# A change to a kernel

A Trainium2 kernel in raw Bass. Each change is traced through the code before it is run; then its result is given, and at the end why.

## The inputs

From the reference program:

~~~python
D_MODEL = 1024
BATCH = 1
SEQ = 1024
DEPTH = 1
MIX_WIDTH = D_MODEL
GLA_WIDTH = MIX_WIDTH // 2
POOL_WIDTH = MIX_WIDTH - GLA_WIDTH
GLA_HEADS = 4
GLA_DV = GLA_WIDTH // GLA_HEADS
GLA_DK = GLA_DV // 2
GLA_KEY_WIDTH = GLA_HEADS * GLA_DK
GLA_GATE_RANK = 16
GLA_TAU = 16.0
GLA_CHUNK = 64
POOL_WINDOWS = (2, 4, 8, 16)
POOL_GROUPS = len(POOL_WINDOWS)
POOL_GROUP_WIDTH = POOL_WIDTH // POOL_GROUPS
PEER_HEADS = 8
PEER_NKEYS = 128
PEER_EXPERTS = PEER_NKEYS * PEER_NKEYS
PEER_QDIM = 256
PEER_HALF = PEER_QDIM // 2
PEER_TOPK = 16
PEER_TOKEN_BLOCK = 128
N_MOD = 6
EPS = 1e-6
IN_SIZES = (GLA_KEY_WIDTH, GLA_KEY_WIDTH, GLA_WIDTH, GLA_WIDTH, GLA_GATE_RANK, GLA_GATE_RANK, POOL_WIDTH)
IN_COLS = sum(IN_SIZES)
IN_SPLITS = tuple(int(s) for s in np.cumsum(IN_SIZES)[:-1])
kernel_name = "hybrid_gla_pool_peer_encoder_layer"
_drawn_inputs = setup_inputs
def setup_inputs(seed: int = 0) -> dict:
    key = jax.random.key(seed)
    ks = jax.random.split(key, 24)
    L, D = DEPTH, D_MODEL
    f32 = jnp.float32
    def nrm(k, shape, scale):
        return jax.random.normal(k, shape, f32) * scale
    def gain(k, shape):
        return 1.0 + 0.01 * jax.random.normal(k, shape, f32)
    return {
        "x": jax.random.normal(ks[0], (BATCH, SEQ, D), f32),
        "c": jax.random.normal(ks[1], (BATCH, D), f32),
        "w_mod": nrm(ks[2], (L, D, N_MOD * D), 0.5 * D ** -0.5),
        "b_mod": nrm(ks[3], (L, N_MOD * D), 0.01),
        "g_pre_mix": gain(ks[4], (L, D)),
        "g_post_mix": gain(ks[5], (L, D)),
        "w_in": nrm(ks[6], (L, D, IN_COLS), D ** -0.5),
        "w_alpha_f": nrm(ks[7], (L, GLA_GATE_RANK, GLA_KEY_WIDTH), GLA_GATE_RANK ** -0.5),
        "b_alpha_f": nrm(ks[8], (L, GLA_KEY_WIDTH), 0.01),
        "w_alpha_b": nrm(ks[9], (L, GLA_GATE_RANK, GLA_KEY_WIDTH), GLA_GATE_RANK ** -0.5),
        "b_alpha_b": nrm(ks[10], (L, GLA_KEY_WIDTH), 0.01),
        "g_gla_head": gain(ks[11], (L, GLA_WIDTH)),
        "w_pool": nrm(ks[12], (L, POOL_GROUPS, POOL_GROUP_WIDTH, POOL_GROUP_WIDTH), POOL_GROUP_WIDTH ** -0.5),
        "pool_scale": gain(ks[13], (L, POOL_WIDTH)),
        "w_out": nrm(ks[14], (L, MIX_WIDTH, D), MIX_WIDTH ** -0.5),
        "g_pre_ffn": gain(ks[15], (L, D)),
        "g_post_ffn": gain(ks[16], (L, D)),
        "w_peer_q": nrm(ks[17], (L, D, PEER_HEADS * PEER_QDIM), D ** -0.5),
        "peer_sub_keys": nrm(ks[18], (L, PEER_HEADS, 2, PEER_NKEYS, PEER_HALF), PEER_HALF ** -0.5),
        "peer_u": nrm(ks[19], (L, PEER_EXPERTS, D), D ** -0.5),
        "peer_v": nrm(ks[20], (L, PEER_EXPERTS, D), PEER_HEADS ** -0.5),
    }
def setup_inputs(seed=0):
    import zlib
    import numpy as np
    out = dict(_drawn_inputs(seed))
    spreads = {}
    factors = {'g_pre_mix': 2.835,
     'g_post_mix': 3.119,
     'b_alpha_f': 7.443,
     'b_alpha_b': 6.528,
     'g_gla_head': 4.303,
     'pool_scale': 3.539,
     'g_post_ffn': 8.0}
    for name, (base, spread) in spreads.items():
        noise = np.random.default_rng([zlib.crc32(name.encode()), seed]).standard_normal(out[name].shape)
        drawn = base * np.exp(spread * noise) if base else spread * noise
        out[name] = jnp.asarray(drawn.astype(out[name].dtype))
    for name, factor in factors.items():
        out[name] = (out[name] * factor).astype(out[name].dtype)
    return out
~~~

## The kernel

This version passes the check below. Parts that the changes do not touch are left out, as marked.

~~~python
from contextlib import ExitStack
import numpy as np
import concourse.bass as bass
from concourse import mybir
F32 = mybir.dt.float32
F32R = mybir.dt.float32r
U32 = mybir.dt.uint32
ALU = mybir.AluOpType
ACT = mybir.ActivationFunctionType
AX = mybir.AxisListType.X
P = 128
D = 1024
S = 1024
KC = D // P
TT = S // P
HALF = 512
N_MOD = 6
EPS = 1e-6
GLA_HEADS, GLA_DK, GLA_DV = 4, 64, 128
PAIRS = GLA_HEADS // 2
CHUNK = 64
NCHUNK = S // CHUNK
TAU = 16.0
RANK = 16
WINDOWS = (2, 4, 8, 16)
PAD = WINDOWS[-1] // 2
HEADS, NKEYS, TOPK = 8, 128, 16
QTILES = 2 * HEADS
LOWEST = -3.0e38
N = NKEYS
CHOSEN = HEADS * TOPK
# ... lines 32 to 39 left out
RAWS, SPLITS, GELUS, ACTS, ROWS = 4, 3, 3, 4, 7
TURN = 8
# ... lines 42 to 52 left out
BATCH = 8
GTOK = 2 * BATCH
GROUP = 8
GATE_BATCHES = P // BATCH
# ... lines 57 to 60 left out
DENSE_FROM = GATES_FROM + GATES_EVERY * (DENSE * GATE_STEPS - 1) + 3
DENSE_ORDER = (2, 3, 0, 1)
ROWS_FROM, PICKS = 134, 4
VECS = [("b_mod", N_MOD * KC), ("g_pre_mix", KC), ("g_post_mix", KC), ("b_alpha_f", PAIRS),
        ("b_alpha_b", PAIRS), ("g_gla_head", GLA_HEADS), ("pool_scale", 4), ("g_pre_ffn", KC), ("g_post_ffn", KC)]
VCOL = {}
for _name, _n in VECS:
    VCOL[_name] = (sum(n for _, n in VCOL.values()), _n)
# ... lines 69 to 76 stand in the diff
def split_hi(act, hi, raw):
# ... lines 78 to 85 stand in the diff
                cols = slice(half * HALF, (half + 1) * HALF)
                done = pe.matmul(acc[:, cols], w, a[:, k, cols], start=first, stop=last)
    return done
class Layer:
    def __init__(self, nc, t_in, out):
        self.nc, self.i, self.out = nc, t_in, out
def layer(nc, t_in, out):
    g = Layer(nc, t_in, out)
    with ExitStack() as ctx:
        def sem(name):
            return ctx.enter_context(nc.semaphore(name))
        def small(name, shape, dt=F32):
            return ctx.enter_context(nc.sbuf_tensor(name, shape, dt))
        g.sem = sem
# ... lines 100 to 103 left out
        g.gate_d = nc.dram_tensor("gate_d", (DTOK // GTOK, P, NKEYS, GTOK), F32, kind="Internal").ap()
        g.consts = small("consts", [P, 4 * P])
        g.ident, g.iota = g.consts[:, 0:P], g.consts[:, P:2 * P]
        g.mask_f, g.mask_b = g.consts[:, 2 * P:3 * P], g.consts[:, 3 * P:4 * P]
        g.vecs = small("vecs", [P, NVEC])
        g.vec = lambda name: g.vecs[:, VCOL[name][0]:VCOL[name][0] + VCOL[name][1]]
        g.mod = small("mod", [P, N_MOD * KC])
        g.scale1 = small("scale1", [P, KC])
# ... lines 112 to 115 left out
        g.rstd = small("rstd", [P, 4 * TT])
        g.eps = small("eps", [P, 1])
# ... lines 118 to 121 left out
        g.at = lambda name, kb, shape, dt=F32: nc.alloc_sbuf_tensor_at(name, shape, dt, offset=base + int(kb * 1024))
        g.a_hi = g.at("a_hi", 128, [P, KC, S], F32R)
        g.a_lo = g.at("a_lo", 160, [P, KC, S], F32R)
        modulation(g)
        projections(g)
        g.early.close()
        attention(g)
        with nc.psum_tensor("mix0", [P, D], F32) as mix0, nc.psum_tensor("mix1", [P, D], F32) as mix1:
# ... lines 130 to 164 stand in the diff
    g.early = ExitStack()
    g.early_sems = []
    def sem(name):
        g.early_sems.append(g.early.enter_context(nc.semaphore(name)))
# ... lines 169 to 199 stand in the diff
            act.activation(g.silu_row[:], g.silu_row[:], ACT.Silu).then_inc(silu_ready, 1)
            for t in range(TT):
                act.wait_ge(x_in[t], 16)
                if t:
                    act.wait_ge(ssq_ready, t)
                act.activation(junk[:], x[:, t, :], ACT.Square, accum_out=g.ssq[:, t:t + 1]).then_inc(ssq_ready, 1)
# ... lines 206 to 247 stand in the diff
    nc, i, sem = g.nc, g.i, g.sem
    g.z = g.at("z", 0, [P, QKRP, S])
    za = g.at("za", 48, [P, S])
    g.prefix = [g.at(f"prefix{d}", 52 + 8 * d, [P, PAIRS, S]) for d in range(2)]
    g.v = [g.at(f"v{t}", kb, [P, GLA_HEADS * GLA_DV]) for t, kb in enumerate((48, 50, 68, 70, 72, 74, 124, 126))]
    soft = g.z[:, 8:8 + PAIRS, :]
    reset = g.z[:, QKRP - 1, :]
    w_alpha = g.at("w_alpha", 194, [P, GLA_HEADS * GLA_DK])
    g.gamma = g.at("gamma", 195, [P, 2, PAIRS, NCHUNK])
    reset_in, w_alpha_in = sem("reset_in"), sem("w_alpha_in")
    logits, logit_out, exp_ready, ln_ready, scan_ready = (sem(n) for n in (
        "logits", "logit_out", "exp_ready", "ln_ready", "scan_ready"))
# ... lines 260 to 266 stand in the diff
    win = [g.at(f"win{n}", 76 + 4.125 * n, [P, width]) for n in range(2)]
    pooled = g.at("pooled", 84.25, [P, S])
    w_pool = g.at("w_pool", 88.25, [P, 4, P])
    edges = g.at("edges", 90.25, [P, 4, 2 * PAD])
    edge_tmp = g.at("edge_tmp", 90.5, [P, 2 * PAD])
    pool_in, silu_done, pooled_ready, pool_mm, pool_out = (sem(n) for n in (
        "pool_in", "silu_r", "pooled_ready", "pool_mm", "pool_out"))
    POOL_AT = {2: 0, 4: 1, 6: 2}
# ... lines 275 to 288 stand in the diff
        @block.sync
        def _(sp):
# ... lines 291 to 309 stand in the diff
        @block.scalar
        def _(act):
            def split(n):
                act.wait_ge(raw_in[n % 2], (n // 2 + 1) * 16)
                split_hi(act, w_hi[n % 2][:], raw[n % 2][:]).then_inc(hi_ready, 1)
            def evacuate(n):
                act.wait_ge(tile_done, n + 1)
                scale = GLA_DK ** -0.5 if n in QUERY_TILES else 1.0
                act.activation(z_of(n), acc[n % 2][:], ACT.Copy, scale=scale).then_inc(tile_out, 1)
            def exponential(d):
# ... lines 320 to 324 left out
                act.activation(flat(soft), flat(soft), ACT.Exp, scale=-1.0).then_inc(exp_ready, 1)
            def logarithm(d):
                act.wait_ge(exp_ready, 2 * d + 2)
                act.activation(flat(soft), flat(soft), ACT.Ln, bias=1.0).then_inc(ln_ready, 1)
            for n in range(QKRP - 1):
# ... lines 330 to 333 left out
                if n in EXP_AT:
                    exponential(EXP_AT.index(n))
                if n - 1 in EXP_AT:
                    logarithm(EXP_AT.index(n - 1))
            for n in range(VP):
                m = QKRP + 1 + n
                act.wait_ge(raw_in[m % 2], (m // 2 + 1) * 16)
                split_hi(act, piece(wv_hi, n), raw[m % 2][:]).then_inc(hi_ready, 1)
            evacuate(QKRP - 1)
            evacuate(QKRP)
            act.wait_ge(tile_out, QKRP)
            act.activation(g.z[:, 4:8, :], g.z[:, 4:8, :], ACT.Silu).then_inc(silu_done, 1)
            def pool_group_out(n):
                act.wait_ge(pool_mm, n + 1)
                act.activation(g.z[:, 8 + n, :], acc[0][:], ACT.Copy, scale=g.vec("pool_scale")[:, n:n + 1])\
                   .then_inc(pool_out, 1)
            for t in range(TT):
                if t in POOL_AT:
                    pool_group_out(POOL_AT[t])
                act.wait_ge(v_done, t + 1)
                act.activation(g.v[t][:], acc[1][:, (t % 2) * HALF:(t % 2 + 1) * HALF], ACT.Copy).then_inc(v_out, 1)
            pool_group_out(3)
        @block.vector
        def _(dve):
            def split(n):
                dve.wait_ge(hi_ready, n + 1)
# ... lines 360 to 367 stand in the diff
                dve.wait_ge(logits, d * PAIRS + pair + 1)
                dve.tensor_scalar(g.prefix[d][:, pair, :], lps[:], bias[:, pair:pair + 1], None, ALU.add).then_inc(logit_out, 1)
            def scan(d):
                dve.wait_ge(ln_ready, d + 1)
                dve.wait_ge(logit_out, (d + 1) * PAIRS)
                la = flat(g.prefix[d][:])
                dve.scalar_tensor_tensor(la, la, 0.0, flat(soft), ALU.min, ALU.subtract)
                dve.wait_ge(reset_in, 16)
                dve.drain()
                for pair in range(PAIRS):
                    row = g.prefix[d][:, pair, :]
# ... lines 379 to 392 stand in the diff
                m = QKRP + 1 + n
                dve.wait_ge(hi_ready, m + 1)
                split_lo(dve, piece(wv_lo, n), raw[m % 2][:], piece(wv_hi, n)).then_inc(lo_ready, 1)
            rest = slice(MOD_FIRST, MOD_TILES)
            dve.tensor_tensor(g.mod[:, rest], g.mod[:, rest], g.vec("b_mod")[:, rest], ALU.add)
            dve.drain()
            dve.scalar_tensor_tensor(g.scale2[:], g.mod[:, 4 * KC:5 * KC], 1.0, g.vec("g_pre_ffn"), ALU.add, ALU.mult)
            dve.tensor_tensor(g.gate_cols[:, 0:KC], g.mod[:, 2 * KC:3 * KC], g.vec("g_post_mix"), ALU.mult)
            dve.tensor_tensor(g.gate_cols[:, KC:], g.mod[:, 5 * KC:6 * KC], g.vec("g_post_ffn"), ALU.mult)
            dve.drain()
            half = KC // 2
            def gate_row(n):
# ... lines 405 to 407 left out
                dve.tensor_copy(g.gate_rows[:, n // 2, n % 2 * HALF:(n % 2 + 1) * HALF], rows[:]).then_inc(rows_ready, 1)
            def pool_group(n, w):
                p = g.z[:, 8 + n, :]
                dve.drain()
                dve.tensor_copy(win[0][:, PAD:PAD + S], p)
                src, dst, m, lo, hi = win[0], win[1], 1, 0, width
                while m < w:
                    left, right = (1, 0) if m == 1 else (m // 2, m // 2)
                    lo, hi = lo + left, hi - right
                    dve.drain()
                    dve.tensor_tensor(dst[:, lo:hi], src[:, lo - left:hi - left], src[:, lo + right:hi + right], ALU.add)
                    src, dst, m = dst, src, 2 * m
                if n:
                    dve.wait_ge(pool_mm, n)
                dve.drain()
# ... lines 423 to 428 left out
                dve.drain()
# ... lines 430 to 433 left out
                if n < 3:
                    dve.drain()
                    dve.memset(win[0][:, 0:PAD], 0.0)
                    dve.memset(win[0][:, PAD + S:width], 0.0)
            dve.wait_ge(tile_done, QKRP + 1)
            dve.wait_ge(tile_out, QKRP + 1)
# ... lines 440 to 448 left out
        def _(pe):
            def make_rows(n):
# ... lines 451 to 453 left out
                for k in range(KC // 2):
                    last = pe.matmul(rows[:, k * P:(k + 1) * P], spread[:, k, :], g.ident, start=True, stop=True)
                last.then_inc(rows_ps, 1)
            def pool_product(n):
# ... lines 458 to 460 left out
                else:
                    pe.wait_ge(tile_out, QKRP + 1)
                for half in range(2):
                    cols = slice(half * HALF, (half + 1) * HALF)
                    last = pe.matmul(acc[0][:, cols], w_pool[:, n, :], pooled[:, cols], start=True, stop=True)
                last.then_inc(pool_mm, 1)
            def logit(d, pair):
                if d == 0 and pair == 0:
                    pe.wait_ge(w_alpha_in, 16)
                    pe.wait_ge(tile_out, 1)
                else:
                    pe.wait_ge(logit_out, d * PAIRS + pair)
                rows = slice(64 * d, 64 * d + RANK)
                for half in range(2):
                    cols = slice(half * HALF, (half + 1) * HALF)
                    last = pe.matmul(lps[:, cols], w_alpha[rows, pair * P:(pair + 1) * P], za[rows, cols], start=True, stop=True)
# ... lines 477 to 483 stand in the diff
            pe.wait_ge(tile_out, QKRP)
            for t in range(TT):
                if t >= 2:
                    pe.wait_ge(v_out, t - 1)
                if t in POOL_AT:
                    pool_product(POOL_AT[t])
                if t in ROWS_AT:
                    make_rows(ROWS_AT[t])
                dst = acc[1][:, (t % 2) * HALF:(t % 2 + 1) * HALF]
                for k in range(KC):
                    ah, al = g.a_hi[:, k, t * P:(t + 1) * P], g.a_lo[:, k, t * P:(t + 1) * P]
# ... lines 495 to 500 left out
def attention(g):
    nc, i, sem = g.nc, g.i, g.sem
# ... lines 503 to 505 left out
    back = g.at("back", 76, [P, PAIRS, S])
    e_end = [g.at(f"e_end{d}", 84 + 8 * d, [P, PAIRS, S]) for d in range(2)]
# ... lines 508 to 518 left out
    chunks = lambda a, pair: a[:, pair, :].rearrange("p (n c) -> p n c", c=CHUNK)
# ... lines 520 to 530 left out
    with ExitStack() as banks:
# ... lines 532 to 536 left out
        block = banks.enter_context(nc.Block())
# ... lines 538 to 546 left out
        def _(pe):
# ... lines 548 to 556 left out
            for n in range(steps):
                if n >= 2:
                    pe.wait_ge(upd_done, n - 1)
                for d in range(2):
                    c = chunk_at(d, n)
                    rows = slice(CHUNK * (c % 2), CHUNK * (c % 2) + CHUNK)
# ... lines 563 to 583 left out
            for m in range(TT * PAIRS):
# ... lines 585 to 596 left out
                for d in range(2):
                    for half in range(2):
                        c = 2 * t + half
                        rows = slice(CHUNK * half, CHUNK * (half + 1))
# ... lines 601 to 607 left out
        def _(dve):
# ... lines 609 to 619 left out
            for d in range(2):
                dve.wait_ge(end_exp, d + 1)
                dve.tensor_tensor(flat(g.k_end[d]), keys, flat(e_end[d]), ALU.mult).then_inc(k_end_done, 1)
# ... lines 623 to 626 left out
            dve.drain()
            for n in range(steps):
# ... lines 629 to 636 left out
                dve.drain()
            def invert(t):
                dve.wait_ge(o_root, t + 1)
                cols = slice(t * GLA_HEADS, (t + 1) * GLA_HEADS)
                dve.reciprocal(g.rstd[:, cols], g.rstd[:, cols]).then_inc(o_rstd, 1)
            for m in range(TT * PAIRS):
# ... lines 643 to 645 left out
                for d, mask in ((0, g.mask_f), (1, g.mask_b)):
                    if d:
                        dve.drain()
# ... lines 649 to 653 left out
        def _(pool):
# ... lines 655 to 657 left out
            for d in range(2):
                pool.wait_ge(q_exp, d + 1)
                pool.tensor_tensor(flat(g.q_dec[d]), queries, flat(e_q), ALU.mult).then_inc(queries_done, 1)
                pool.wait_ge(inv_exp, d + 1)
                pool.tensor_tensor(flat(g.k_inv[d]), keys, flat(e_inv[d]), ALU.mult).then_inc(keys_done, 1)
        @block.scalar
        def _(act):
# ... lines 665 to 668 left out
            act.activation(flat(e_q), flat(prefix[0]), ACT.Exp, scale=1.0 / TAU).then_inc(q_exp, 1)
            act.wait_ge(tail_ready, 1)
            act.activation(flat(e_end[0]), flat(e_end[0]), ACT.Exp, scale=1.0 / TAU).then_inc(end_exp, 1)
            for pair in range(PAIRS):
                last = act.activation(chunks(e_end[1], pair)[:, :, 1:], chunks(prefix[1], pair)[:, :, :CHUNK - 1], ACT.Exp,
                                      scale=1.0 / TAU)
            last.then_inc(end_exp, 1)
            act.activation(flat(e_inv[0]), flat(prefix[0]), ACT.Exp, scale=-1.0 / TAU).then_inc(inv_exp, 1)
            act.wait_ge(back_ready, 1)
            act.wait_ge(inv_exp, 1)
            for n, (d, pair, q) in enumerate(groups):
                act.wait_ge(kt_ps, n + 1)
                act.activation(k_tok[d][:, 4 * q:4 * q + 4, pair * P:(pair + 1) * P], tr[n % 2], ACT.Copy).then_inc(kt_out, 1)
            act.wait_ge(queries_done, 1)
            act.activation(flat(e_q), flat(back), ACT.Exp, scale=1.0 / TAU).then_inc(q_exp, 1)
            act.wait_ge(q_exp, 2)
            act.activation(flat(back), flat(back), ACT.Exp, scale=-1.0 / TAU).then_inc(inv_exp, 1)
            for t in range(TT):
# ... lines 687 to 695 left out
                act.activation(g.rstd[:, cols], g.ssq[:, cols], ACT.Sqrt, scale=1.0 / GLA_DV, bias=g.eps[:]).then_inc(o_root, 1)
# ... lines 697 to 704 left out
def mix_out(g):
    nc, i, sem = g.nc, g.i, g.sem
# ... lines 707 to 710 left out
    raw, wo_in = g.wo_raw, g.wo_in
    xn = [g.at(f"xn{s}", 4 * s, [P, D]) for s in range(2)]
# ... lines 713 to 715 left out
    hf = [g.at(f"hf_e{s}", 24 + 4 * s, [P, KC, P]) for s in range(2)]
# ... lines 717 to 720 left out
        sem(n) for n in ("wo_hi_r", "wo_lo_r", "ot_ps", "mf_ready", "m_hi_r", "pooled_lo", "heads_lo", "mixed"))
    mix_root, x1_ready, x1_root, xn_done, xt_ps, hf_ready, a_hi_ready, a_ready = (sem(n) for n in (
        "mix_root", "x1_ready", "x1_root", "xn_done", "xt_ps", "hf_ready", "a_hi_ready", "a_ready"))
    act_self = sem("act_self_e")
    with ExitStack() as banks:
        otp = [banks.enter_context(nc.psum_tensor(f"otp{n}", [P, KC, P], F32)) for n in range(2)]
        mps = g.mps
        block = banks.enter_context(nc.Block())
        flat = lambda a: a[:].rearrange("p a b -> p (a b)")
        @block.sync
        def _(sp):
            for n in range(WO_AHEAD, KC):
                if n >= WO_SLOTS:
                    sp.wait_ge(wo_lo_ready, n - WO_SLOTS + 1)
                sp.dma_start(raw[n][:], i["w_out"][:, MIX_ORDER[n], :]).then_inc(wo_in[n], 16)
# ... lines 736 to 753 left out
        def _(pool):
            for n in range(KC - GLA_HEADS):
                k = MIX_ORDER[n]
                pool.wait_ge(m_hi_ready, n + 1)
                split_lo(pool, m_lo[:, k, :], g.z[:, 4 + k, :], m_hi[:, k, :]).then_inc(pooled_lo, 1)
        @block.scalar
        def _(act):
            for n, k in enumerate(MIX_ORDER):
# ... lines 762 to 764 left out
                split_hi(act, wo_hi[:, n, :], raw[n][:]).then_inc(wo_hi_ready, 1)
                if k < GLA_HEADS:
                    act.wait_ge(mf_ready, k + 1)
                split_hi(act, m_hi[:, k, :], mf[k][:] if k < GLA_HEADS else g.z[:, 4 + k, :]).then_inc(m_hi_ready, 1)
            def modulate(t):
# ... lines 770 to 772 left out
                for k in range(KC):
                    last = act.activation(hf[t % 2][:, k, :], otp[t % 2][:, k, :], ACT.Identity,
                                          bias=g.mod[:, 3 * KC + k:3 * KC + k + 1], scale=g.scale2[:, k:k + 1])
                last.then_inc(hf_ready, 1)
                act.wait_ge(hf_ready, t + 1)
                split_hi(act, g.a_hi[:, :, t * P:(t + 1) * P], hf[t % 2][:]).then_inc(a_hi_ready, 1)
            for t in range(TT):
# ... lines 780 to 782 left out
                act.activation(g.rstd[:, 2 * t:2 * t + 1], g.ssq[:, 2 * t:2 * t + 1], ACT.Sqrt, scale=1.0 / D,
                               bias=g.eps[:]).then_inc(mix_root, 1)
# ... lines 785 to 787 left out
                act.activation(g.rstd[:, 2 * t + 1:2 * t + 2], g.ssq[:, 2 * t + 1:2 * t + 2], ACT.Sqrt, scale=1.0 / D,
                               bias=g.eps[:]).then_inc(x1_root, 1)
# ... lines 790 to 795 left out
        def _(dve):
            def split_wo(n):
                dve.wait_ge(wo_hi_ready, n + 1)
                split_lo(dve, wo_lo[:, n, :], raw[n][:], wo_hi[:, n, :]).then_inc(wo_lo_ready, 1)
            for k in range(GLA_HEADS):
                split_wo(k)
                dve.wait_ge(ot_ps, k + 1)
                dve.scalar_tensor_tensor(mf[k][:], flat(otp[k % 2]), g.vec("g_gla_head")[:, k:k + 1], g.z[:, 4 + k, :],
                                         ALU.mult, ALU.mult).then_inc(mf_ready, 1)
            for k in range(GLA_HEADS):
# ... lines 806 to 808 left out
                split_lo(dve, m_lo[:, k, :], mf[k][:], m_hi[:, k, :]).then_inc(heads_lo, 1)
            def modulated(t):
                dve.wait_ge(a_hi_ready, t + 1)
                cols = slice(t * P, (t + 1) * P)
                split_lo(dve, g.a_lo[:, :, cols], hf[t % 2][:], g.a_hi[:, :, cols]).then_inc(a_ready, 1)
            for t in range(TT):
                dve.wait_ge(mix_root, t + 1)
                dve.reciprocal(g.rstd[:, 2 * t:2 * t + 1], g.rstd[:, 2 * t:2 * t + 1])
                dve.drain()
                dve.scalar_tensor_tensor(junk_v[:], mps[t % 2][:], g.rstd[:, 2 * t:2 * t + 1], g.gate_rows[:, 0, :],
                                         ALU.mult, ALU.mult)
                dve.drain()
                dve.wait_ge(xt_in[t % 2], 16 * (t // 2 + 1))
                dve.tensor_tensor(xt[t % 2][:], xt[t % 2][:], junk_v[:], ALU.add).then_inc(x1_ready, 1)
                dve.wait_ge(x1_root, t + 1)
                dve.reciprocal(g.rstd[:, 2 * t + 1:2 * t + 2], g.rstd[:, 2 * t + 1:2 * t + 2])
                dve.drain()
# ... lines 826 to 835 left out
        def _(pe):
# ... lines 837 to 850 left out
            def transpose_xn(t):
                pe.wait_ge(xn_done, t + 1)
                if t >= 2:
                    pe.wait_ge(hf_ready, t - 1)
# ... lines 855 to 889 left out
def split_query(g, act, s):
    act.wait_ge(g.wq_in[s], 16)
    split_hi(act, g.wq_hi[s][:], g.wq_raw[s][:]).then_inc(g.wq_hi_ready, 1)
def split_query_lo(g, dve, s):
    dve.wait_ge(g.wq_hi_ready, s + 1)
    split_lo(dve, g.wq_lo[s][:], g.wq_raw[s][:], g.wq_hi[s][:]).then_inc(g.wq_lo_ready, 1)
# ... lines 896 to 905 left out
def topk_stage(g, dve, stage, scores, tops_out, chosen_out, read_all, done):
# ... lines 907 to 910 left out
    dve.drain()
# ... lines 912 to 962 left out
    else:
        dve.tensor_reduce(chosen_out, match, AX, ALU.add).then_inc(done, 1)
# ... lines 965 to 974 left out
def shift_topk(g, dve, gates, tops, n):
    dve.drain()
    dve.tensor_tensor(gates, tops, tops[:, :, 0:1].to_broadcast([P, n, TOPK]), ALU.subtract).then_inc(g.shifted, 1)
def norm_topk(g, dve, gates, n, turn):
    norm = g.norm[:, 0:n]
    dve.wait_ge(g.exps, turn + 1)
    dve.tensor_reduce(norm, gates, AX, ALU.add)
    dve.drain()
    dve.reciprocal(norm, norm)
    dve.drain()
    return dve.tensor_tensor(gates, gates, norm.unsqueeze(2).to_broadcast([P, n, TOPK]), ALU.mult)
def chosen_rows(g, dve, s, chosen):
    dve.scalar_tensor_tensor(g.eidx[:, s, :].rearrange("p (h k) -> p h k", k=TOPK), chosen[:, :, :, 1], float(NKEYS),
                             chosen[:, :, :, 0], ALU.mult, ALU.add)
    dve.drain()
    return dve.tensor_scalar(g.aidx[:, s, :], g.eidx[:, s, :], float((EARLY if s < EARLY else LATE) * P),
                             g.token_col[:, s:s + 1], ALU.mult, ALU.add)
def token_numbers(g, dve):
    dve.scalar_tensor_tensor(g.match[:].rearrange("p a b -> p (a b)")[:, 0:P], g.ident, 1.0, g.iota, ALU.mult, ALU.mult,
                             accum_out=g.token_col[:, 0:1])
    dve.drain()
# ... lines 996 to 998 left out
    x, at = divmod(m - TOPK_FROM, TOPK_PERIOD)
# ... lines 1000 to 1004 left out
    x, at = divmod(step, GATE_STEPS)
# ... lines 1006 to 1011 left out
def gate_buffer(b):
    block = b // 2
# ... lines 1014 to 1026 left out
def rows_by(m):
    if m < ROWS_FROM:
        return 0
    late = 2 * N - 1
    rows = 12 * (min(m, late) - ROWS_FROM + 1) // 5
# ... lines 1032 to 1036 left out
def expert_buffers(g):
    nc, sem = g.nc, g.sem
# ... lines 1039 to 1052 left out
    g.rows = [g.at(f"rows{s}", (0, 4, 8, 12, 16, 20, 24)[s], [P, D]) for s in range(ROWS)]
# ... lines 1054 to 1056 left out
    g.raw = [g.at(f"raw{s}", 54 + 4 * s, [P, D]) for s in range(RAWS)]
# ... lines 1058 to 1083 left out
    g.raw_in = [sem(f"raw_in{s}") for s in range(RAWS)]
    g.hi_ready, g.lo_ready, g.tile_done, g.gelu_done = (sem(n) for n in ("hi_ready", "lo_ready", "tile_done", "gelu_done"))
# ... lines 1086 to 1102 left out
def load_raw(g, sp, m):
    src = g.i["u"][m % N] if m < 2 * N else g.i["v"][m - 2 * N]
    sp.dma_start(g.raw[m % RAWS][:], src).then_inc(g.raw_in[m % RAWS], 16)
# ... lines 1106 to 1113 left out
def split_expert_hi(g, act, m):
    act.wait_ge(g.raw_in[m % RAWS], 16 * (m // RAWS + 1))
    if m >= SPLITS:
        act.wait_ge(g.tile_done, m - SPLITS + 1)
    split_hi(act, g.hi[m % SPLITS][:], g.raw[m % RAWS][:]).then_inc(g.hi_ready, 1)
def split_expert_lo(g, dve, m):
    dve.wait_ge(g.hi_ready, m + 1)
    split_lo(dve, g.lo[m % SPLITS][:], g.raw[m % RAWS][:], g.hi[m % SPLITS][:]).then_inc(g.lo_ready, 1)
def expert_product(g, pe, m, later=0):
    pe.wait_ge(g.lo_ready, m + 1 + later)
# ... lines 1124 to 1127 left out
    acc, w_hi, w_lo = g.mps[m % 2], g.hi[m % SPLITS], g.lo[m % SPLITS]
# ... lines 1129 to 1136 left out
        for w, a, first, last in ((wh, g.a_hi, k == 0, False), (wh, g.a_lo, False, False), (wl, g.a_hi, False, k == KC - 1)):
            for dst, cols in parts:
                done = pe.matmul(dst, w, a[:, k, cols], start=first, stop=last)
    done.then_inc(g.tile_done, 1)
# ... lines 1141 to 1157 left out
def retrieval_scalar(g, act):
    def stage_out(n):
# ... lines 1160 to 1163 left out
        act.activation(g.stage[n % STAGES][:], g.sps[n % 2], ACT.Copy).then_inc(g.s_out, 1)
    for n in range(QTILES):
        act.wait_ge(g.q_done, n + 1)
        act.activation(g.q[n % 2][:], g.mps[n % 2][:], ACT.Copy).then_inc(g.q_out, 1)
        if n + 2 < QTILES:
            act.wait_ge(g.wq_in[n % 2], 16 * (n // 2 + 2))
            split_hi(act, g.wq_hi[n % 2][:], g.wq_raw[n % 2][:]).then_inc(g.wq_hi_ready, 1)
# ... lines 1171 to 1175 left out
def retrieval_vector(g, dve):
    def split(n):
        dve.wait_ge(g.wq_hi_ready, n + 1)
        split_lo(dve, g.wq_lo[n % 2][:], g.wq_raw[n % 2][:], g.wq_hi[n % 2][:]).then_inc(g.wq_lo_ready, 1)
# ... lines 1180 to 1196 left out
def retrieval_tensor(g, pe):
    def product(n, halves=(0, 1)):
        pe.wait_ge(g.wq_lo_ready, n + 1)
        tile_product(pe, g.mps[n % 2], g.wq_hi[n % 2], g.wq_lo[n % 2], g.a_hi, g.a_lo, halves).then_inc(g.q_done, 1)
# ... lines 1201 to 1208 left out
        product(n, halves=(1,))
# ... lines 1210 to 1216 left out
def sweeps_sync(g, sp):
# ... lines 1218 to 1233 left out
    for m in range(2 * N):
        sp.wait_ge(g.lo_ready, m + 1)
        load_raw(g, sp, m + RAWS)
        x, at = topk_turn(m)
# ... lines 1238 to 1242 left out
        if x is not None and batch > 0 and batch % 2 == 1:
            b = x * GATE_BATCHES + batch
            sp.wait_ge(g.gate_out, b + 1)
            block = g.gate_d[b // 2].rearrange("p (k n) t -> p k (n t)", k=KC)
            sp.dma_start(block, g.gate_block[gate_buffer(b)]).then_inc(g.gate_stored[gate_buffer(b)], 16)
# ... lines 1248 to 1261 left out
    for n in range(N):
        m = 2 * N + n
        if m + RAWS < 3 * N:
            sp.wait_ge(g.lo_ready, m + 1)
# ... lines 1266 to 1272 left out
        if n % GROUP == 0 and n // GROUP + 1 < N // GROUP:
            if n == 0:
                sp.wait_ge(g.tile_done, 2 * N)
# ... lines 1276 to 1289 left out
def sweeps_scalar(g, act):
    def exponents(gates, turn):
        act.wait_ge(g.shifted, turn + 1)
        act.activation(gates, gates, ACT.Exp).then_inc(g.exps, 1)
    def gate_evacuation(b):
# ... lines 1295 to 1298 left out
        act.activation(g.gate_columns(b), g.gate_psum(0), ACT.Copy).then_inc(g.gate_high, 1)
    def weigh(b, part):
        act.wait_ge(g.compared, b + 1)
        onehot, first = g.onehot_2[onehot_buffer(b)], b % GATE_BATCHES * BATCH
        gate = (g.gate_hi[:].bitcast(F32), g.slots[:, 2, :])[part]
        for t in range(BATCH):
            last = act.activation(onehot[:, t, part * NKEYS:(part + 1) * NKEYS], onehot[:, t, NKEYS:].bitcast(F32), ACT.Copy,
                                  scale=gate[:, first + t:first + t + 1])
        last.then_inc(g.onehot_ready, 1)
    def activate(m):
        act.wait_ge(g.tile_done, m + 1)
# ... lines 1310 to 1313 left out
        else:
            wide = LATE * P // 2
            act.activation(g.gelu[m % GELUS][:].rearrange("p (a b) -> p a b", b=wide),
                           g.mps[m % 2][:].rearrange("p (a b) -> p a b", b=HALF)[:, :, 0:wide], ACT.Gelu).then_inc(g.gelu_done, 1)
# ... lines 1318 to 1343 left out
        x, at = topk_turn(m)
# ... lines 1345 to 1359 left out
def sweeps_vector(g, dve):
# ... lines 1361 to 1368 left out
    def compare(b):
        first = b % GATE_BATCHES * BATCH
# ... lines 1371 to 1374 left out
        for n, rows in enumerate((g.onehot_1[u], g.onehot_2[u][:, :, NKEYS:])):
# ... lines 1376 to 1383 left out
        x, at = topk_turn(m)
# ... lines 1385 to 1415 left out
    def add_row(e):
        turn, col = divmod(e, TURN)
# ... lines 1418 to 1493 left out
def sweeps_gpsimd(g, pool):
    v_table = g.i["v"].rearrange("n p d -> (n p) d")
    act_tables = [a.rearrange("n p s -> (n p s)").unsqueeze(1) for a in (g.act_early, g.act_late)]
    index = lambda a, e: a[:, e // CHOSEN, e % CHOSEN:e % CHOSEN + 1]
# ... lines 1498 to 1500 left out
    def pick_act(e):
        turn = e // TURN
# ... lines 1503 to 1533 left out
        for n, src in enumerate((chosen[:, :, 0], chosen[:, :, 1], g.gates_a[:, x % 2].rearrange("p h k -> p (h k)"))):
# ... lines 1535 to 1589 left out
def experts(g):
    nc = g.nc
    expert_buffers(g)
    with nc.psum_tensor("sps_all", [P, 2, TT, NKEYS], F32) as sps_all, nc.Block() as block:
# ... lines 1594 to 1620 left out
def lay_out(a):
# ... lines 1622 to 1624 left out
    tiles = lambda w, n: f(w.reshape(KC, P, n, P).transpose(2, 1, 0, 3).reshape(n, P, KC * P))
    rows = lambda w: f(w.reshape(-1, P, w.shape[1]).transpose(1, 0, 2))
    w_in = one["w_in"]
    kw, vw = GLA_HEADS * GLA_DK, GLA_HEADS * GLA_DV
    at = np.cumsum([0, kw, kw, vw, vw, RANK, RANK, D - vw])
# ... lines 1630 to 1669 left out
~~~

## The check

Each version is built for the chip and then run in the instruction-level simulator with its race detector on. The run must end, and the outputs must be finite and agree with the reference within bounds. A version can fail by a data race, a semaphore race, a deadlock, NaN or inf, wrong values, a read of memory that it has not written, or a refusal by the build. The simulator fills memory that was never written with NaN and refuses most reads of bytes that still belong to an earlier tile. The race detector takes semaphore waits and drains, with what follows from them, as order. Queue order serves between TensorE's matmuls and transposes, except in the row-tile case below; on another engine it does not order a compute instruction's write after an earlier compute instruction's read, whatever the distance. It also counts as data races, when nothing orders them, two engines on one PSUM bank and 32-partition quadrant, reads included; two matmuls from different row tiles of one tiling mode into one bank and quadrant; and two Pool instructions in which different Q7 cores both read or both write the same 16 partitions, the cores being counted from each operand's start partition. A wait on an engine's compute instruction covers its earlier compute instructions. Most reads of SBUF or PSUM bytes last written under another tensor's name are refused, padding included.

## Change 1, to the kernel above

~~~diff
--- before.py
+++ after.py
@@ -69,8 +69,7 @@
 NVEC = sum(n for _, n in VECS)
 MOD_TILES = N_MOD * KC
 MOD_FIRST = 2 * KC
-MOD_LOAD = 2
-MOD_PER_PAIR = 5
+MOD_AT, MOD_GROUP = (3, 4, 5, 7, 8, 10, 11), 5
 QKRP = 12
 EXP_AT, SCAN_AT, SCANS_BY = (3, 6), (6, 9), 9
 QUERY_TILES = (1, 2)
@@ -78,8 +77,8 @@
     return act.activation(hi, raw, ACT.Copy)
 def split_lo(dve, lo, raw, hi):
     return dve.tensor_tensor(lo, raw, hi.bitcast(F32), ALU.subtract)
-def tile_product(pe, acc, w_hi, w_lo, a_hi, a_lo, halves=(0, 1)):
-    for k in range(KC):
+def tile_product(pe, acc, w_hi, w_lo, a_hi, a_lo, halves=(0, 1), chunks=range(KC)):
+    for k in chunks:
         wh, wl = w_hi[:, k * P:(k + 1) * P], w_lo[:, k * P:(k + 1) * P]
         for w, a, first, last in ((wh, a_hi, k == 0, False), (wh, a_lo, False, False), (wl, a_hi, False, k == KC - 1)):
             for half in halves:
@@ -130,35 +129,12 @@
             g.mps = [mix0, mix1]
             mix_out(g)
             experts(g)
-def modulate_transposed(g, tag, xn, hf, tp, scale, shift, sems, act, dve, pe):
-    s_tp, s_hf, s_hi, s_lo = sems
-    if pe is not None:
-        for k in range(KC):
-            if k >= 2:
-                pe.wait_ge(s_hf, k - 1)
-            for t in range(TT):
-                last = pe.transpose(tp[k % 2][:, t * P:(t + 1) * P], xn[:, t, k * P:(k + 1) * P], g.ident)
-            last.then_inc(s_tp, 1)
-    if act is not None:
-        for k in range(KC):
-            act.wait_ge(s_tp, k + 1)
-            if k >= 2:
-                act.wait_ge(s_lo, k - 1)
-            act.activation(hf[k % 2][:], tp[k % 2][:], ACT.Identity, bias=shift[:, k:k + 1],
-                           scale=scale[:, k:k + 1]).then_inc(s_hf, 1)
-    if dve is not None:
-        for k in range(KC):
-            dve.wait_ge(s_hf, k + 1)
-            dve.tensor_copy(g.a_hi[:, k, :], hf[k % 2][:]).then_inc(s_hi, 1)
-            dve.wait_ge(s_hi, k + 1)
-            split_lo(dve, g.a_lo[:, k, :], hf[k % 2][:], g.a_hi[:, k, :]).then_inc(s_lo, 1)
 def mod_column(g, dve, col, w):
     return dve.scalar_tensor_tensor(w, w, 1.0, g.silu_row[:], ALU.mult, ALU.mult, accum_out=g.mod[:, bass.ds(col, 1)])
 def modulation(g):
     nc, i = g.nc, g.i
-    early = MOD_TILES - MOD_PER_PAIR * QKRP // 2
     x = g.at("x", 0, [P, TT, D])
-    w_mod = g.at("w_mod", 32, [P, early, D])
+    w_mod = [g.at(f"w_mod{k}", kb, [P, 2, D]) for k, kb in enumerate((68, 76, 84, 32, 40, 48, 56, 92))]
     hf = [g.at(f"hf{s}", 104 + 4 * s, [P, S]) for s in range(2)]
     junk = g.at("junk_a", 112, [P, D])
     g.silu_row = g.at("silu_row", 124, [P, D])
@@ -169,31 +145,41 @@
         return g.early_sems[-1]
     consts_in, vecs_in, c_in = sem("consts_in"), sem("vecs_in"), sem("c_in")
     x_in = [sem(f"x_in{t}") for t in range(TT)]
-    w_mod_in = [sem(f"w_mod_in{s}") for s in range(early // MOD_LOAD)]
-    silu_ready, eps_ready, ssq_ready, root_ready, xn_ready = (sem(n) for n in (
-        "silu_ready", "eps_ready", "ssq_ready", "root_ready", "xn_ready"))
-    cols_ready = sem("cols_ready")
+    w_mod_in = [sem(f"w_mod_in{k}") for k in range(KC)]
+    silu_ready, eps_ready, ssq_ready, root_ready, rstd_ready, xn_ready = (sem(n) for n in (
+        "silu_ready", "eps_ready", "ssq_ready", "root_ready", "rstd_ready", "xn_ready"))
+    cols_ready, turned, hf_ready, a_hi_ready, a_lo_ready = (sem(n) for n in (
+        "cols_ready", "turned", "hf_ready", "a_hi_ready", "a_lo_ready"))
     g.w_raw = [g.at(f"w_raw{s}", 68 + 4 * s, [P, D]) for s in range(2)]
     g.w_hi = [g.at(f"w_hi{s}", 76 + 4 * s, [P, D], F32R) for s in range(2)]
     g.w_lo = [g.at(f"w_lo{s}", 84 + 4 * s, [P, D], F32R) for s in range(2)]
     g.w_raw_in = [g.sem(f"w_raw_in{s}") for s in range(2)]
     g.w_hi_ready, g.w_lo_ready = g.sem("w_hi_ready"), g.sem("w_lo_ready")
-    sems = tuple(sem(n) for n in ("tp_a", "hf_a", "hi_a", "lo_a"))
+    g.acc_banks = ExitStack()
+    g.acc = [g.acc_banks.enter_context(nc.psum_tensor(f"acc{n}", [P, S], F32)) for n in range(2)]
     with nc.psum_tensor("tp_a0", [P, S], F32) as tp0, nc.psum_tensor("tp_a1", [P, S], F32) as tp1, nc.Block() as block:
         tp = [tp0, tp1]
         @block.sync
         def _(sp):
+            def load_columns(k):
+                src = i["w_mod"].rearrange("(s n) p d -> n p s d", n=KC)[k, :, 0:2, :]
+                sp.dma_start(w_mod[k][:], src).then_inc(w_mod_in[k], 16)
             sp.dma_start(g.silu_row[:], i["c"].to_broadcast([P, D])).then_inc(c_in, 16)
+            load_columns(0)
             for t in range(TT):
                 sp.dma_start(x[:, t, :], i["x"][t * P:(t + 1) * P, :]).then_inc(x_in[t], 16)
             sp.dma_start(g.vecs[:], i["vecs"]).then_inc(vecs_in, 16)
             sp.dma_start(g.consts[:], i["consts"]).then_inc(consts_in, 16)
-            for s in range(early // MOD_LOAD):
-                tiles = slice(s * MOD_LOAD, (s + 1) * MOD_LOAD)
-                sp.dma_start(w_mod[:, tiles, :], i["w_mod"][tiles].rearrange("n p d -> p n d")).then_inc(w_mod_in[s], 16)
-            sp.wait_ge(cols_ready, 1)
+            load_columns(1)
+            load_columns(2)
             for n in range(2):
+                sp.wait_ge(cols_ready, 1)
                 sp.dma_start(g.w_raw[n][:], weight_tile(i, n)).then_inc(g.w_raw_in[n], 16)
+            for k in range(3, KC):
+                load_columns(k)
+            for n in range(2, 4):
+                sp.wait_ge(g.w_lo_ready, n - 1)
+                sp.dma_start(g.w_raw[n % 2][:], weight_tile(i, n)).then_inc(g.w_raw_in[n % 2], 16)
         @block.scalar
         def _(act):
             act.wait_ge(c_in, 16)
@@ -206,42 +192,86 @@
             act.wait_ge(ssq_ready, TT)
             act.wait_ge(eps_ready, 1)
             act.activation(g.rstd[:, 0:TT], g.ssq[:, 0:TT], ACT.Sqrt, scale=1.0 / D, bias=g.eps[:]).then_inc(root_ready, 1)
-            act.wait_ge(cols_ready, 1)
-            modulate_transposed(g, "a", x, hf, tp, g.scale1, g.mod[:, 0:KC], sems, act, None, None)
-            for n in range(2):
-                act.wait_ge(g.w_raw_in[n], 16)
-                split_hi(act, g.w_hi[n][:], g.w_raw[n][:]).then_inc(g.w_hi_ready, 1)
+            act.wait_ge(rstd_ready, 1)
+            for t in range(TT):
+                last = act.activation(x[:, t, :], x[:, t, :], ACT.Copy, scale=g.rstd[:, t:t + 1])
+            last.then_inc(xn_ready, 1)
+            for k in range(KC):
+                act.wait_ge(turned, k + 1)
+                act.wait_ge(cols_ready, k // 2 + 1)
+                scale, shift = g.scale1[:, k:k + 1], g.mod[:, k:k + 1]
+                act.activation(g.a_hi[:, k, :], tp[k % 2][:], ACT.Identity, bias=shift, scale=scale).then_inc(a_hi_ready, 1)
+                if k >= 2:
+                    act.wait_ge(a_lo_ready, k - 1)
+                act.activation(hf[k % 2][:], tp[k % 2][:], ACT.Identity, bias=shift, scale=scale).then_inc(hf_ready, 1)
+                if k < 2:
+                    act.wait_ge(g.w_raw_in[k], 16)
+                    act.wait_ge(cols_ready, 1)
+                    split_hi(act, g.w_hi[k][:], g.w_raw[k][:]).then_inc(g.w_hi_ready, 1)
         @block.vector
         def _(dve):
-            dve.memset(g.eps[:], EPS).then_inc(eps_ready, 1)
-            dve.wait_ge(root_ready, 1)
-            dve.reciprocal(g.rstd[:, 0:TT], g.rstd[:, 0:TT])
-            dve.drain()
-            for t in range(TT):
-                last = dve.tensor_scalar(x[:, t, :], x[:, t, :], g.rstd[:, t:t + 1], None, ALU.mult)
-            last.then_inc(xn_ready, 1)
-            dve.wait_ge(silu_ready, 1)
-            for n in range(MOD_FIRST):
-                dve.wait_ge(w_mod_in[n // MOD_LOAD], 16)
-                mod_column(g, dve, n, w_mod[:, n, :])
-            dve.wait_ge(vecs_in, 16)
-            dve.drain()
-            dve.tensor_tensor(g.mod[:, 0:MOD_FIRST], g.mod[:, 0:MOD_FIRST], g.vec("b_mod")[:, 0:MOD_FIRST], ALU.add)
-            dve.drain()
-            dve.scalar_tensor_tensor(g.scale1[:], g.mod[:, KC:2 * KC], 1.0, g.vec("g_pre_mix"), ALU.add, ALU.mult)\
-               .then_inc(cols_ready, 1)
-            for n in range(MOD_FIRST, early):
-                dve.wait_ge(w_mod_in[n // MOD_LOAD], 16)
-                mod_column(g, dve, n, w_mod[:, n, :])
-            modulate_transposed(g, "a", x, hf, tp, None, None, sems, None, dve, None)
-            for n in range(2):
+            def columns(k):
+                dve.wait_ge(w_mod_in[k], 16)
+                for s in range(2):
+                    mod_column(g, dve, s * KC + k, w_mod[k][:, s, :])
+            def finish_columns(k):
+                both = lambda a: a[:, 0:2 * KC].rearrange("p (s k) -> p s k", s=2)[:, :, k:k + 2]
+                dve.drain()
+                dve.tensor_tensor(both(g.mod), both(g.mod), both(g.vec("b_mod")), ALU.add)
+                dve.drain()
+                dve.scalar_tensor_tensor(g.scale1[:, k:k + 2], g.mod[:, KC + k:KC + k + 2], 1.0,
+                                         g.vec("g_pre_mix")[:, k:k + 2], ALU.add, ALU.mult).then_inc(cols_ready, 1)
+            def low(k):
+                dve.wait_ge(hf_ready, k + 1)
+                split_lo(dve, g.a_lo[:, k, :], hf[k % 2][:], g.a_hi[:, k, :]).then_inc(a_lo_ready, 1)
+            def weights_low(n):
                 dve.wait_ge(g.w_hi_ready, n + 1)
                 split_lo(dve, g.w_lo[n][:], g.w_raw[n][:], g.w_hi[n][:]).then_inc(g.w_lo_ready, 1)
+            dve.memset(g.eps[:], EPS).then_inc(eps_ready, 1)
+            dve.wait_ge(silu_ready, 1)
+            columns(0)
+            dve.wait_ge(root_ready, 1)
+            dve.reciprocal(g.rstd[:, 0:TT], g.rstd[:, 0:TT]).then_inc(rstd_ready, 1)
+            columns(1)
+            dve.wait_ge(vecs_in, 16)
+            finish_columns(0)
+            columns(2)
+            columns(3)
+            finish_columns(2)
+            low(0)
+            weights_low(0)
+            columns(4)
+            low(1)
+            weights_low(1)
+            columns(5)
+            finish_columns(4)
+            low(2)
+            columns(6)
+            low(3)
+            columns(7)
+            finish_columns(6)
+            for k in range(4, KC):
+                low(k)
         @block.tensor
         def _(pe):
+            def turn(k):
+                if k >= 2:
+                    pe.wait_ge(hf_ready, k - 1)
+                    pe.wait_ge(a_hi_ready, k - 1)
+                for t in range(TT):
+                    last = pe.transpose(tp[k % 2][:, t * P:(t + 1) * P], x[:, t, k * P:(k + 1) * P], g.ident)
+                last.then_inc(turned, 1)
             pe.wait_ge(consts_in, 16)
             pe.wait_ge(xn_ready, 1)
-            modulate_transposed(g, "a", x, hf, tp, None, None, sems, None, None, pe)
+            turn(0)
+            turn(1)
+            for k in range(KC - 1):
+                if k + 2 < KC:
+                    turn(k + 2)
+                pe.wait_ge(a_lo_ready, k + 1)
+                for n in range(2):
+                    pe.wait_ge(g.w_lo_ready, n + 1)
+                    tile_product(pe, g.acc[n], g.w_hi[n], g.w_lo[n], g.a_hi, g.a_lo, chunks=(k,))
 def weight_tile(i, n):
     return i["w_rank"] if n == 0 else i["w_qkrp"][n - 1] if n <= QKRP else i["w_v"][n - QKRP - 1]
 def projections(g):
@@ -260,7 +290,7 @@
     raw, w_hi, w_lo, raw_in, hi_ready, lo_ready = g.w_raw, g.w_hi, g.w_lo, g.w_raw_in, g.w_hi_ready, g.w_lo_ready
     wv_hi = g.at("wv_hi", 92, [P, KC, HALF], F32R)
     wv_lo = g.at("wv_lo", 108, [P, KC, HALF], F32R)
-    w_mod = g.at("w_mod_b", 104, [P, MOD_PER_PAIR, D])
+    w_mod = g.at("w_mod_b", 104, [P, MOD_GROUP, D])
     spread = g.at("spread", 192, [P, KC // 2, P])
     w_mod_in = sem("w_mod_b_in")
     width = S + 2 * PAD
@@ -275,14 +305,13 @@
     ROWS_AT = {4: 0, 6: 1, 7: 2}
     mod_done, spread_ready, rows_ps, rows_ready = (sem(n) for n in (
         "mod_b_done", "spread_ready", "rows_ps", "rows_ready"))
-    early = MOD_TILES - MOD_PER_PAIR * QKRP // 2
     tile_done, tile_out = sem("z_done"), sem("z_out")
     v_done, v_out = sem("v_done"), sem("v_out")
     VP = KC * HALF // D
-    with nc.psum_tensor("acc_b0", [P, S], F32) as acc0, nc.psum_tensor("acc_b1", [P, S], F32) as acc1, \
-            nc.psum_tensor("rows", [P, HALF], F32) as rows, nc.psum_tensor("logit", [P, S], F32) as lps, \
+    mod_group = lambda r: (MOD_FIRST + MOD_GROUP * r, min(MOD_GROUP, MOD_TILES - MOD_FIRST - MOD_GROUP * r))
+    acc = g.acc
+    with g.acc_banks, nc.psum_tensor("rows", [P, HALF], F32) as rows, nc.psum_tensor("logit", [P, S], F32) as lps, \
             nc.Block() as block:
-        acc = [acc0, acc1]
         flat = lambda a: a.rearrange("p a b -> p (a b)")
         z_of = lambda n: za[:] if n == 0 else g.z[:, n - 1, :]
         piece = lambda t, n: t[:, 2 * n:2 * n + 2, :].rearrange("p a b -> p (a b)")
@@ -291,19 +320,19 @@
             for done in g.early_sems:
                 sp.sem_clear(done)
             late = i["w_mod"].rearrange("n p d -> p n d")
-            sp.dma_start(w_mod[:], late[:, early:early + MOD_PER_PAIR, :]).then_inc(w_mod_in, 16)
+            def load_columns(r):
+                first, count = mod_group(r)
+                sp.dma_start(w_mod[:, 0:count, :], late[:, first:first + count, :]).then_inc(w_mod_in, 16)
+            load_columns(0)
             sp.dma_start(w_alpha[:], i["w_alpha"]).then_inc(w_alpha_in, 16)
             sp.dma_start(reset, i["reset"]).then_inc(reset_in, 16)
-            for r in range(1, QKRP // 2):
-                for n in (2 * r, 2 * r + 1):
-                    sp.wait_ge(lo_ready, n - 1)
-                    sp.dma_start(raw[n % 2][:], weight_tile(i, n)).then_inc(raw_in[n % 2], 16)
-                sp.wait_ge(mod_done, r)
-                first = early + r * MOD_PER_PAIR
-                sp.dma_start(w_mod[:], late[:, first:first + MOD_PER_PAIR, :]).then_inc(w_mod_in, 16)
-            for n in range(QKRP, QKRP + 1 + VP):
-                sp.wait_ge(lo_ready, n - 1)
-                sp.dma_start(raw[n % 2][:], weight_tile(i, n)).then_inc(raw_in[n % 2], 16)
+            for n in range(2, QKRP + 1 + VP):
+                if n + 2 < QKRP + 1 + VP:
+                    sp.wait_ge(lo_ready, n + 1)
+                    sp.dma_start(raw[n % 2][:], weight_tile(i, n + 2)).then_inc(raw_in[n % 2], 16)
+                if n in MOD_AT and n != MOD_AT[-1]:
+                    sp.wait_ge(mod_done, MOD_AT.index(n) + 1)
+                    load_columns(MOD_AT.index(n) + 1)
             sp.wait_ge(tile_done, QKRP)
             sp.dma_start(w_pool[:], i["w_pool"]).then_inc(pool_in, 16)
             sp.dma_start(edges[:], i["edges"]).then_inc(pool_in, 16)
@@ -360,8 +389,9 @@
                 split_lo(dve, w_lo[n % 2][:], raw[n % 2][:], w_hi[n % 2][:]).then_inc(lo_ready, 1)
             def mod_columns(r):
                 dve.wait_ge(w_mod_in, (r + 1) * 16)
-                for s in range(MOD_PER_PAIR):
-                    last = mod_column(g, dve, early + r * MOD_PER_PAIR + s, w_mod[:, s, :])
+                first, count = mod_group(r)
+                for s in range(count):
+                    last = mod_column(g, dve, first + s, w_mod[:, s, :])
                 last.then_inc(mod_done, 1)
             def logit(d, pair):
                 bias = g.vec("b_alpha_f" if d == 0 else "b_alpha_b")
@@ -379,14 +409,13 @@
                     last = dve.tensor_tensor_scan(row, reset, row, 0.0, ALU.mult, ALU.add)
                 last.then_inc(scan_ready, 1)
             for n in range(2, QKRP):
-                if n % 2 == 0:
-                    mod_columns(n // 2 - 1)
                 split(n)
+                if n in MOD_AT:
+                    mod_columns(MOD_AT.index(n))
                 if n - 2 < 2 * PAIRS:
                     logit((n - 2) // PAIRS, (n - 2) % PAIRS)
                 if n in SCAN_AT:
                     scan(SCAN_AT.index(n))
-            mod_columns(QKRP // 2 - 1)
             split(QKRP)
             dve.drain()
             for n in range(VP):
@@ -477,7 +506,8 @@
                 last.then_inc(logits, 1)
             for n in range(QKRP + 1):
                 pe.wait_ge(lo_ready, n + 1)
-                tile_product(pe, acc[n % 2], w_hi[n % 2], w_lo[n % 2], g.a_hi, g.a_lo).then_inc(tile_done, 1)
+                chunks = (KC - 1,) if n < 2 else range(KC)
+                tile_product(pe, acc[n % 2], w_hi[n % 2], w_lo[n % 2], g.a_hi, g.a_lo, chunks=chunks).then_inc(tile_done, 1)
                 if 0 < n <= 2 * PAIRS:
                     logit((n - 1) // PAIRS, (n - 1) % PAIRS)
             pe.wait_ge(lo_ready, QKRP + 1 + VP)
~~~

### Trace

1. Hunks in order.
 - Constants: `MOD_AT, MOD_GROUP` replace `MOD_LOAD`, `MOD_PER_PAIR`.
 - `tile_product` gains `chunks`.
 - `modulate_transposed` goes away.
 - `modulation`: `w_mod` becomes eight [P,2,D] buffers. The semaphores `rstd_ready`, `turned`, `hf_ready`, `a_hi_ready`, `a_lo_ready` are new. `g.acc` takes PSUM early. SP also loads weight tiles 2 and 3. ACT scales x and writes `a_hi` and `hf`. DVE makes columns in pairs. PE starts chunks 0 to 6 of tiles 0 and 1.
 - `projections`: `acc` is inherited, SP has a new tile/column loop, DVE uses `MOD_AT`, and PE does only chunk 7 for n < 2.

2. SBUF addresses. Each `w_mod[k]` is 2·1024·4 = 8 KiB: 68-76, 76-84, 84-92, 32-40, 40-48, 48-56, 56-64, 92-100. x is 0-32, `hf` 104-112, junk 112-116, `silu_row` 124-128. The only overlaps are buffer 0 with `w_raw` (68-76), buffer 1 with `w_hi` (76-84), and buffer 2 with `w_lo` (84-92).

3. Can a weight DMA hit columns still being read? SP does `sp.wait_ge(cols_ready, 1)`, incremented in `finish_columns(0)`, after `columns(0)` and `columns(1)` on DVE. Both are complete by then, so `w_raw` is free. ACT writes `w_hi[k]` after the same wait, so buffer 1 is free. `weights_low(0)` writes 84-88 after `columns(2)`, `columns(3)` and the drains of `finish_columns(2)`. Those drains supply the same-engine order.

4. Are the columns the right ones? With n=KC, `"(s n) p d -> n p s d"` at [k, :, 0:2] gives tiles k and 8+k. `mod_column` writes s*KC+k, the same two. `finish_columns(0)` touches mod columns 0,1,8,9 and the last one 6,7,14,15. Each has a drain before the bias and another before scale1. The increments make `cols_ready` 1, 2, 3, 4, and ACT at k waits k//2+1: 1,1,2,2,3,3,4,4. ACT reads column k while later DVE writes go to other columns, so no byte is shared.

5. The scaling of x moves to ACT. Its in-place write follows its own Square reads: `act.wait_ge(ssq_ready, TT)` covers those. The factor is written by ACT's Sqrt, inverted by DVE after `root_ready`, and read after `rstd_ready`. PE reads x after `xn_ready`, whose increment sits on the last of the eight in-order ACT instructions. The operands are an SBUF tile and a [P,1] scale, legal for the engine.

6. tp and hf reuse. `turn(2)` waits `hf_ready` ≥ 1 and `a_hi_ready` ≥ 1, so both ACT reads of `tp[0]` are finished. `turn(7)` waits ≥ 6, which is k=5 on `tp[1]`. ACT rewrites `hf[0]` at k=2 after `a_lo_ready` ≥ 1, thus after `low(0)`. Does `low(k)` know `a_hi` is ready? It waits only on `hf_ready`, but the `a_hi` write is the earlier ACT instruction and the wait covers it. PE reads chunk k after `a_lo_ready` k+1, and through it `a_hi` as well.

7. Values: `a_hi` gets the rounded F32R result and `hf` the same affine in fp32 from the same PSUM bytes; `a_lo` is their difference. That equals the old split.

8. PSUM: `g.acc` takes 2·4 KiB = 4 banks and tp 4 more, exactly 8. In `projections` acc 4, rows 1, logit 2 make 7. The `with g.acc_banks` is entered first and released last. While PE writes one tp or acc, ACT reads another tp, so no bank is shared at once. Accumulation: k=0 has start on each half, and each half is one bank. Transposes clear only their own bank. The Trainium skill's PSUM page states that `first_mm` clears bits over the bank it writes, so sums in acc survive until chunk 7, which starts nothing and ends with stop. Four banks stay open at once without sharing.

9. Is there a cycle? DVE: columns 0, reciprocal, columns 1, finish 0, columns 2 and 3, finish 2, low 0. ACT k=0 needs turned 1 and cols 1, then raw tile 0, which SP loads on cols 1. ACT k=2 needs cols 2 and `a_lo_ready` 1. DVE's `low(2)` comes after finish 4 and needs `hf_ready` 3, which ACT k=2 gives. ACT k=4 needs cols 3 and a_lo 3, both already issued. ACT k=6 needs cols 4, posted before `low(4)`, and a_lo 5 from `low(4)`, which needs only k=4. PE at k=0 wants `w_lo_ready` 2; ACT k=1 and `weights_low(1)` do not depend on a product. ACT k=2's turned 3 is issued ahead of that wait; k=3's turned 4 comes after the k=0 product, whose wait needs ACT only up to k=1. SP columns 3 to 7 follow the two weight loads and block nobody. No cycle.

10. Weight tiles 2 and 3: SP waits `w_lo_ready` 1 and 2 before overwriting raw 0 and 1. Both readers are done, since DVE's wait followed ACT's split. `raw_in` goes to 32 only after ACT's wait for 16 was met. The later ACT `split(2)` wants (2//2+1)*16 = 32, which agrees.

11. `projections` SP loop: n=2 waits lo 3 and loads tile 4; n=3 waits lo 4, loads tile 5, waits `mod_done` 1, loads group 1; n=14 waits lo 15 and loads tile 16; n=15 and 16 load nothing. Tile 16 is `w_v[3]`, the last. Column groups: first 16, 21, ..., 46, with counts 5·6+2 = 32 = 48−16. DVE has seven hits up to n=11, SP issues groups 0 to 6. From SP, every `mod_done` it waits for needs only loads issued earlier: a group load, `w_alpha`, `reset` and the tiles up to n, of which 0 to 3 were loaded in `modulation` and a later tile n at step n−2. No deadlock.

12. `w_mod_b` at 104-124 against `wv_hi` piece 3 (104-108): ACT's split for m=16 needs the tile loaded after lo_ready 15, thus after DVE's m=14 and `mod_columns(6)`. `wv_lo` is written by DVE itself after `dve.drain()`. Both close. The final bias on columns 16 to 47 stands behind that drain too.

13. Is `a_lo` chunk 7 ordered before PE's first product in `projections`? `lo_ready` 1 was posted long before `low(7)`, so that wait does not cover it. What separates them is the end of the `nc.Block()`. The printed code relies on that boundary elsewhere: `sp.sem_clear(done)` clears semaphores other engines waited on, and the DMA to 104 overwrites `hf` that DVE read, neither with a semaphore. The same boundary orders chunk 7. The `w_hi` and `w_lo` of tiles 0 and 1 stay live into this block. ACT's lines that gate `split(2)` are left out; before the change they had to protect the full product of tile 0, and `tile_done` is still posted by its last matmul.

14. Names: `hf_ready` and `a_hi_ready` are created again in `mix_out`. The early stack is closed by `g.early.close()` before that, so they do not live together. Whether the builder minds a repeated name is not shown.

15. Weighing: addresses, counts, values and banks close, and no wait cycle is found. The riskiest new access is PE's read of `a_lo` chunk 7, closed by the block boundary that the sem_clear lines also lean on. Residual doubt lies with the repeated semaphore names and left-out lines. The forecast is a pass.

Verdict before the run: it passes the check (chance of passing: 85 in 100).

### Result

The version passed the check. It also gave the right result on a Trainium2 chip.

## Why change 1 passed

A near version read memory that it had not written, or went out of bounds:

~~~text
RuntimeError: Attempt to read data for psum tensor acc_b0 (id: 5) accessed memory that's potentially conflicting with
  - acc_a0 (line 158, 
~~~

From that version to this one:

~~~diff
--- before.py
+++ after.py
@@ -156,8 +156,8 @@
     g.w_raw_in = [g.sem(f"w_raw_in{s}") for s in range(2)]
     g.w_hi_ready, g.w_lo_ready = g.sem("w_hi_ready"), g.sem("w_lo_ready")
-    with nc.psum_tensor("acc_a0", [P, S], F32) as acc0, nc.psum_tensor("acc_a1", [P, S], F32) as acc1, \
-            nc.psum_tensor("tp_a0", [P, S], F32) as tp0, nc.psum_tensor("tp_a1", [P, S], F32) as tp1, nc.Block() as block:
+    g.acc_banks = ExitStack()
+    g.acc = [g.acc_banks.enter_context(nc.psum_tensor(f"acc{n}", [P, S], F32)) for n in range(2)]
+    with nc.psum_tensor("tp_a0", [P, S], F32) as tp0, nc.psum_tensor("tp_a1", [P, S], F32) as tp1, nc.Block() as block:
         tp = [tp0, tp1]
-        g.first_acc = [acc0, acc1]
         @block.sync
         def _(sp):
@@ -272,5 +272,5 @@
                 for n in range(2):
                     pe.wait_ge(g.w_lo_ready, n + 1)
-                    tile_product(pe, g.first_acc[n], g.w_hi[n], g.w_lo[n], g.a_hi, g.a_lo, chunks=(k,))
+                    tile_product(pe, g.acc[n], g.w_hi[n], g.w_lo[n], g.a_hi, g.a_lo, chunks=(k,))
 def weight_tile(i, n):
     return i["w_rank"] if n == 0 else i["w_qkrp"][n - 1] if n <= QKRP else i["w_v"][n - QKRP - 1]
@@ -310,8 +310,7 @@
     VP = KC * HALF // D
     mod_group = lambda r: (MOD_FIRST + MOD_GROUP * r, min(MOD_GROUP, MOD_TILES - MOD_FIRST - MOD_GROUP * r))
-    with nc.psum_tensor("acc_b0", [P, S], F32) as acc0, nc.psum_tensor("acc_b1", [P, S], F32) as acc1, \
-            nc.psum_tensor("rows", [P, HALF], F32) as rows, nc.psum_tensor("logit", [P, S], F32) as lps, \
+    acc = g.acc
+    with g.acc_banks, nc.psum_tensor("rows", [P, HALF], F32) as rows, nc.psum_tensor("logit", [P, S], F32) as lps, \
             nc.Block() as block:
-        acc = [acc0, acc1]
         flat = lambda a: a.rearrange("p a b -> p (a b)")
         z_of = lambda n: za[:] if n == 0 else g.z[:, n - 1, :]
~~~

The easiest place to break is the sum that crosses two blocks. PE adds chunks 0 to 6 of tiles 0 and 1 in `modulation`, and only `(KC - 1,)` in `projections`, where `first` is `k == 0`. That last chunk therefore starts nothing: it adds to PSUM bytes written earlier.

The lines that keep it right are `g.acc = [g.acc_banks.enter_context(nc.psum_tensor(f"acc{n}", ...` and, later, `acc = g.acc` with `with g.acc_banks, ...`. One pair of tensors stays allocated across both blocks, each under one name, and `rows` and `logit` cannot take its banks: 4 + 1 + 2 = 7 of 8.

The near version wrote the partial sums through `acc_a0`/`acc_a1` and closed them, then opened `acc_b0`/`acc_b1`. Its message reports a read of `acc_b0` conflicting with `acc_a0`. The reading instruction is not named; likely it is the accumulating matmul of chunk 7. The deciding rule comes from the check's text, confirmed by the message: most reads of SBUF or PSUM bytes last written under another tensor's name are refused.

The PSUM page of the Trainium skill says the written bits belong to physical PSUM, so at the same banks the sum might survive on a chip. The near version on a chip: not run.

The trace in hindsight. The forecast was right. Steps 1 and 8 decided it: `acc` is inherited and held until the end, the banks total 8 and then 7, and chunk 7 "starts nothing". It closed the survival of the values and the allocation, but never stated the check's rule on the tensor's name, which is what the near version broke. 

Step 13 rested on the end of `nc.Block()` as an order, inferred from `sp.sem_clear(done)`, and on the left-out ACT lines before `split(2)`. Step 14 left open the repeated names `hf_ready` and `a_hi_ready`. The pass settles all three for this version: no race was reported and the build accepted the names.

To carry over. When an accumulation is split across two blocks, check that the matmul without `start` and the later evacuation use the same PSUM tensor, still allocated, as the first chunks, not a new name over the same banks.
